# A change to a kernel

A Trainium2 kernel in raw Bass. Each change is traced through the code before it is run; then its result is given, and at the end why.

## The inputs

From the reference program:

~~~python
D_MODEL = 1024
BATCH = 1
SEQ = 512
DEPTH = 1
HEAD_DIM = 64
A_HEADS = 8
A_Q_RANK = 256
A_V_LATENT = 128
IDX_HEADS = 8
IDX_DIM = 64
B_HEADS = 8
D_FF = 2816
MAX_TOPK = 256
Q_BLOCK = 128
ROPE_THETA = 10000.0
EPS = 1e-6
A_WIDTH = A_HEADS * HEAD_DIM
B_WIDTH = B_HEADS * HEAD_DIM
IN_SPLITS = (A_Q_RANK, HEAD_DIM, A_V_LATENT, IDX_DIM, IDX_HEADS,
             B_WIDTH, B_WIDTH, B_WIDTH, D_MODEL, D_MODEL)
IN_COLS = sum(IN_SPLITS)
RET_HEADS = 8
RET_DK = 64
RET_DV = 128
DN_HEADS = 8
DN_DK = 128
DN_DV = 128
CHUNK = 128
SHORT_CONV = 4
FFN_CONV = 3
ROPE_BASE = 10000.0
GN_EPS = 1e-5
RET_QK = RET_HEADS * RET_DK
RET_V = RET_HEADS * RET_DV
DN_QK = DN_HEADS * DN_DK
DN_V = DN_HEADS * DN_DV
SPLITS = (RET_QK, RET_QK, RET_V, RET_V, DN_QK, DN_QK, DN_V, DN_V, DN_HEADS, DN_HEADS, D_MODEL, D_MODEL)
D_IN = sum(SPLITS)
DN_CONV_CH = 2 * DN_QK + DN_V
_drawn_inputs = setup_inputs
def setup_inputs(seed=0):
    out = dict(first_inputs(seed))
    for name, value in second_inputs(seed + 1).items():
        if name != "x":
            out[name + "_2"] = value
    return out
def setup_inputs(seed=0):
    import zlib
    import numpy as np
    out = dict(_drawn_inputs(seed))
    spreads = {}
    factors = {'g_ffn1': 3.939,
     'g_mix': 3.41,
     'g_cq': 6.108,
     'g_q_a': 8.0,
     'g_k_a': 8.0,
     'g_ffn2': 5.961,
     'ret_norm_g_2': 31.368,
     'dn_norm_g_2': 34.552,
     'ffn_conv_b_2': 64.0,
     'g_mix_2': 4.381,
     'g_ffn_2': 8.0}
    for name, (base, spread) in spreads.items():
        noise = np.random.default_rng([zlib.crc32(name.encode()), seed]).standard_normal(out[name].shape)
        drawn = base * np.exp(spread * noise) if base else spread * noise
        out[name] = __import__('jax').numpy.asarray(drawn.astype(out[name].dtype))
    for name, factor in factors.items():
        out[name] = (out[name] * factor).astype(out[name].dtype)
    return out
~~~

## The kernel

This version passes the check below. Parts that the changes do not touch are left out, as marked.

~~~python
import functools
import itertools
import math
import numpy as np
import concourse.bass as bass
from concourse import mybir
F32 = mybir.dt.float32
F32R = mybir.dt.float32r
I32 = mybir.dt.int32
ALU = mybir.AluOpType
ACT = mybir.ActivationFunctionType
AX = mybir.AxisListType
P = 128
T = 512
NT = T // P
D = 1024
KD = D // P
FF = 2816
KF = FF // P
HALF = 256
STEPS = FF // HALF
# ... lines 22 to 27 left out
NAMES = ['x', 'positions', 'g_ffn1', 'w1_gate', 'w1_up', 'w1_down', 'g_mix', 'w_in', 'g_cq', 'w_uq_a', 'w_q_idx',
# ... lines 29 to 32 left out
def two_blocks_kernel(nc, A, out):
# ... lines 34 to 42 left out
    def sem(name):
        return nc.alloc_semaphore(name)
# ... lines 45 to 47 left out
    xT = at("xT", [P, KD, T])
    h_hi = at("h_hi", [P, KD, T], F32R)
    h_lo = at("h_lo", [P, KD, T], F32R)
    work = at("work", [P, 4096])
    vecs = at("vecs", [P, 4, P])
    ident = at("ident", [P, P])
    ones = at("ones", [P, P])
# ... lines 55 to 57 left out
    wi_raw = at("wi_raw", [P, KD, 8])
# ... lines 59 to 61 left out
    rstat = at("rstat", [P, 64])
    eps_c, one_c = stat[:, 52:53], stat[:, 53:54]
    SCOPE = sb_next[0]
    assert SCOPE % LINE == 0
    PS = nc.alloc_psum_tensor("PS", [P, 8, 512], F32)
    G_FFN1, G_MIX, G_FFN2, G_MIX2, G_FFNB, G_RET, G_DN, G_CQ = 0, 8, 16, 24, 32, 40, 48, 49
    N_ROWS0 = 51
    def gain(base, k):
        return vecs[:, 0, base + k:base + k + 1]
    counts = [("up0", 22), ("dn0", 22), ("mid1", 10), ("merge1", 12), ("wout", 8), ("up1", 22), ("dn1", 22),
              ("ret", 12), ("merge2a", 4), ("dn", 24), ("merge2b", 4), ("wo", 8), ("up2", 22), ("dn2", 22)]
    U = {}
# ... lines 74 to 77 left out
    w_in = [sem("w_in0"), sem("w_in1")]
    w_hi = sem("w_hi")
    w_lo = sem("w_lo")
    w_used = sem("w_used")
    e_in, e_hi, e_lo = [sem("e_in0"), sem("e_in1")], sem("e_hi"), sem("e_lo")
# ... lines 83 to 85 left out
    dve_step, act_step, pool_step = sem("dve_step"), sem("act_step"), sem("pool_step")
    count = {"d": 0, "a": 0, "p": 0}
    def dve_link(ins):
        count["d"] += 1
        ins.then_inc(dve_step, 1)
        nc.vector.wait_ge(dve_step, count["d"])
# ... lines 92 to 99 left out
    def load(sp, u, slot, pieces):
        if not isinstance(u, int) or u >= 2:
            sp.wait_ge(w_lo, u - 1)
        for dst, src in pieces:
            sp.dma_start(dst, src).then_inc(w_in[slot], 16)
    def panel(sp, u, w, k0, nk, c0):
        dst = raw[:, u % 2, 0:nk * 512].rearrange("p (k c) -> p k c", k=nk)
        src = w[k0 * P:(k0 + nk) * P, c0:c0 + 512].rearrange("(k p) c -> p k c", p=P)
        h = nk // 2
        load(sp, u, u % 2, [(dst[:, 0:h], src[:, 0:h]), (dst[:, h:nk], src[:, h:nk])])
    def panel_parts(w, s, k0, c0):
        dst = raw[:, s, :].rearrange("p (k c) -> p k c", k=4)
        src = w[k0 * P:(k0 + 4) * P, c0:c0 + 512].rearrange("(k p) c -> p k c", p=P)
        return [(dst[:, k:k + 1], src[:, k:k + 1]) for k in range(4)]
    def up_parts(wg, wu, s):
        dst = raw[:, s, :].rearrange("p (k c) -> p k c", k=4)
        parts = []
        for k in (0, 2):
            for j, (w, c0) in enumerate((wg, wu)):
# ... lines 119 to 129 left out
    def early_pool(pool, stage):
        for s in range(2):
            pool.wait_ge(e_hi, 2 * EARLY.index(stage) + s + 1)
            pool.tensor_tensor(wl[:, s, EH], raw[:, s, EH], wh[:, s, EH].bitcast(F32), ALU.subtract).then_inc(e_lo, 1)
    def await_early(pe, stage):
        pe.wait_ge(e_lo, 2 * EARLY.index(stage) + 2)
    def round_unit(act, u, slot, half_u, size=2048):
        act.wait_ge(w_in[slot], 32 * (half_u + 1))
        if not isinstance(u, int) or u >= 2:
            act.wait_ge(w_used, u - 1)
        nc.scalar.activation(wh[:, slot, 0:size], raw[:, slot, 0:size], ACT.Copy).then_inc(w_hi, 1)
# ... lines 141 to 143 left out
    def lo_unit(pool, u, slot, size=2048):
        pool.wait_ge(w_hi, u + 1)
        for c in range(0, size, 1024):
            part = slice(c, c + 1024)
            ins = nc.gpsimd.tensor_tensor(wl[:, slot, part], raw[:, slot, part], wh[:, slot, part].bitcast(F32), ALU.subtract)
        ins.then_inc(w_lo, 1)
    def los(pool, u, n, size=2048):
        for j in range(u, u + n):
            lo_unit(pool, j, j % 2, size)
    def mm3(dst, sh, sl, mh, ml, start, stop):
# ... lines 154 to 166 stand in the diff
                    asides[4 * k + m]()
        ins.then_inc(w_used, 1)
        return ins
    def unit_N(pe, u, bank, k0, nk, sh, sl, first, last, ready=None, free=None, asides={}):
        pe.wait_ge(w_lo, u + 1)
        W, L = (x[:, u % 2, 0:nk * 512].rearrange("p (k c) -> p k c", k=nk) for x in (wh, wl))
        for k in range(nk):
            if ready:
                pe.wait_ge(ready[0], ready[1] + k0 + k + 1)
            for t in range(NT):
                a, b = sh[:, k0 + k, t * P:(t + 1) * P], sl[:, k0 + k, t * P:(t + 1) * P]
                dst = PS[:, bank + t, :]
                if free and k == 0:
                    pe.wait_ge(free[0], free[1] + t + 1)
                nc.tensor.matmul(dst, a, W[:, k, :], start=first and k == 0, stop=False)
                nc.tensor.matmul(dst, a, L[:, k, :], start=False, stop=False)
                ins = nc.tensor.matmul(dst, b, W[:, k, :], start=False, stop=last and k == nk - 1)
                if 4 * k + t in asides:
                    asides[4 * k + t]()
        ins.then_inc(w_used, 1)
        return ins
    crow = at("crow", [P, 4, P], offset=SCOPE)
    xnat = at("xnat", [P, NT, D], offset=SCOPE + 2048)
    posi = at("posi", [P, 2 * NT], I32, offset=SCOPE + 2048 + 16384)
# ... lines 191 to 195 left out
    consts_in, x_in, consts_set, crow_T, vecs_set, x_T, angles_set = (
        sem(s) for s in ("consts_in", "x_in", "consts_set", "crow_T", "vecs_set", "x_T", "angles_set"))
    x_ready = sem("x_ready")
    wi_set = sem("wi_set")
    N_CONST_DMAS = 12
    late_in, x_in2 = sem("late_in"), sem("x_in2")
    def start_act_queue(act):
        rows = [(0, G_FFN1, 'g_ffn1', KD), (0, G_MIX, 'g_mix', KD), (0, G_FFN2, 'g_ffn2', KD),
                (0, G_MIX2, 'g_mix_2', KD), (0, G_FFNB, 'g_ffn_2', KD), (0, G_RET, 'ret_norm_g_2', KD),
                (0, G_DN, 'dn_norm_g_2', 1), (0, G_CQ, 'g_cq', 2)]
        for tile, row, name, n in rows:
            act.dma_start(crow[row:row + n, tile, :], A[name][0].rearrange("(k p) -> k p", p=P)).then_inc(consts_in, 16)
        act.dma_start(crow[0:96, 1, :], A['dn_conv_w_2'][0].rearrange("w (k p) -> (w k) p", p=P)).then_inc(consts_in, 16)
# ... lines 209 to 221 stand in the diff
        for j in range(32):
            f = float(np.float32(np.float32(10000.0) ** (-np.float32(2 * j) / np.float32(64))))
            pool.memset(invf[:, j:j + 1], f)
        pool.memset(eps_c, EPS)
        pool.memset(one_c, 1.0)
        pool_link(pool.iota(posi[:, NT:2 * NT], pattern=[[P, NT]], base=0, channel_multiplier=1))
        pool.affine_select(out=ident[:, :], in_=ident[:, :], compare_op=ALU.not_equal, fill=1.0, base=0,
                           pattern=[[-1, P]], channel_multiplier=1).then_inc(consts_set, 1)
    def start_pe(pe):
# ... lines 231 to 244 stand in the diff
                pe.wait_ge(vecs_set, 1)
            for t in range(2 if k < KD - 1 else 0, NT):
                ins = turn(k, t)
            ins.then_inc(x_T, 1)
    def start_dve(dve):
        dve.wait_ge(crow_T, 1)
# ... lines 251 to 262 stand in the diff
        dve_link(dve.tensor_copy(posf[:, :], posi[:, :]))
        dve_link(dve.tensor_tensor(ang[:, :, :], posf[:, :].unsqueeze(2).to_broadcast([P, 2 * NT, 32]),
                                   invf[:, :].unsqueeze(1).to_broadcast([P, 2 * NT, 32]), ALU.mult))
        magic = 1.5 * 2 ** 23
        dve_link(dve.tensor_scalar(turn[:, :, :], ang[:, :, :], 1 / TWO_PI, magic, ALU.mult, ALU.add))
        dve_link(dve.tensor_scalar(turn[:, :, :], turn[:, :, :], magic, None, ALU.subtract))
# ... lines 269 to 283 left out
    H_DONE = (0, 8, 24, 32, 48)
    HF_DONE = {1: 0, 3: 8}
    NORM_AT = (80 * 1024, 0, 80 * 1024, 48 * 1024, 80 * 1024, 16 * 1024)
    nscr = [at(f"norm{n}", [P, 4, T], offset=SCOPE + o) for n, o in enumerate(NORM_AT)]
    rcol = stat[:, 48:52]
    sq_ready, sq_used, ss_ready, sd_ready, hf_ready, hi_ready, h_ready, rcol_set = (
        sem(s) for s in ("sq_ready", "sq_used", "ss_ready", "sd_ready", "hf_ready", "hi_ready", "h_ready", "rcol_set"))
    def raw_low(dve, n, k, g):
        dve.wait_ge(hi_ready, H_DONE[n] + k + 1)
        dve.scalar_tensor_tensor(h_lo[:, k, :], xT[:, k, :], gain(g, k), h_hi[:, k, :].bitcast(F32),
                                 ALU.mult, ALU.subtract).then_inc(h_ready, 1)
    def norm_act(act, n, g, u, cols):
        sq, rstd = nscr[n][:, 0:2, :], nscr[n][:, 3, :]
# ... lines 297 to 304 stand in the diff
            if k >= 2:
                act.wait_ge(sq_used, 7 * n + max(k - 2, 1))
            act.activation(sq[:, k % 2, :], xT[:, k, :], ACT.Square).then_inc(sq_ready, 1)
        rounds(act, u + 2, 1)
        act.activation(stat[:, 63:64], eps_c, ACT.Sqrt)
        act.wait_ge(ss_ready, n + 1)
        if cols:
            act.activation(rcol, PS[:, 6, 0:4], ACT.Sqrt, bias=eps_c, scale=1.0 / D)
        act.activation(rstd, PS[:, 7, :], ACT.Sqrt, bias=eps_c, scale=1.0 / D).then_inc(sd_ready, 1)
    def scaled_high(act, n, k, u):
        act.wait_ge(hf_ready, HF_DONE[n] + k + 1)
        act.wait_ge(w_used, u + 3 + k // 4)
        act.activation(h_hi[:, k, :], nscr[n][:, k % 2, :], ACT.Copy).then_inc(hi_ready, 1)
    def norm_pe(pe, n, cols):
        acc = nscr[n][:, 2, :]
        pe.wait_ge(sq_used, 7 * (n + 1))
        if cols:
            for t in range(NT):
                nc.tensor.matmul(PS[:, 6, t:t + 1], acc[:, t * P:(t + 1) * P], ones[:, 0:1], start=True, stop=True)
        nc.tensor.matmul(PS[:, 7, :], ones[:, :], acc, start=True, stop=True).then_inc(ss_ready, 1)
    def norm_dve(dve, n, g, cols):
# ... lines 326 to 332 left out
        if cols:
            dve.reciprocal(rcol, rcol).then_inc(rcol_set, 1)
        dve_link(dve.reciprocal(rstd, rstd))
    def scaled_dve(dve, n, g, a, b):
        sq, rstd = nscr[n][:, 0:2, :], nscr[n][:, 3, :]
        for k in range(a, b + 1):
            if k < b:
                if k >= 2:
                    dve.wait_ge(h_ready, H_DONE[n] + KD + k - 1)
                dve.scalar_tensor_tensor(sq[:, k % 2, :], xT[:, k, :], gain(g, k), rstd, ALU.mult, ALU.mult).then_inc(hf_ready, 1)
            if k > a:
                dve.wait_ge(hi_ready, H_DONE[n] + KD + k)
                dve.tensor_tensor(h_lo[:, k - 1, :], sq[:, (k - 1) % 2, :], h_hi[:, k - 1, :].bitcast(F32),
                                  ALU.subtract).then_inc(h_ready, 1)
# ... lines 347 to 354 left out
    up_ev, sg_ready, conv_done, prod_ready, a_hi, a_ready, dn_done = (
        sem(s) for s in ("up_ev", "sg_ready", "conv_done", "prod_ready", "a_hi", "a_ready", "dn_done"))
    gate_set, up_set = sem("gate_set"), sem("up_set")
    def up_sp(sp, f, wg, wu):
        u0 = U[f"up{f}"]
        def step(i, s):
            dst = raw[:, s, :].rearrange("p (k c) -> p k c", k=4)
            pieces = []
            for j, (w, c0) in enumerate((wg, wu)):
                src = w[s * 512:(s + 1) * 512, bass.ds(i * HALF + c0, HALF)].rearrange("(k p) c -> p k c", p=P)
                pieces.append((dst[:, :, j * HALF:(j + 1) * HALF], src))
            load(sp, u0 + 2 * i + s, s, pieces)
        if f == 0:
# ... lines 368 to 373 stand in the diff
        with sp.Fori(1, STEPS) as i:
            for s in range(2):
                step(i, s)
    def up_pool(pool, f):
        u0 = U[f"up{f}"]
        with pool.Fori(1, STEPS) as i:
            for s in range(2):
# ... lines 381 to 392 stand in the diff
        pe.wait_ge(out, b0 + 1)
        step(2, 0)
        with pe.Fori(1, STEPS // 2) as pair:
            for i, bank in ((2 * pair + 1, 4), (2 * pair + 2, 0)):
                pe.wait_ge(out, b0 + i - 1)
                step(i, bank)
    def up_act(act, f, aside=None):
        u0, b0, n = U[f"up{f}"], STEPS * f, 2 * f
# ... lines 401 to 415 left out
        def between(j, bank):
            round_unit(act, u0 + 2 * j + 3, 1, u0 // 2 + j + 1)
            evac(j, bank)
            round_unit(act, u0 + 2 * j + 4, 0, u0 // 2 + j + 2)
            high_part(j, bank)
        rounds(act, u0 + 3, 1)
        evac(0, 0)
        rounds(act, u0 + 4, 1)
# ... lines 424 to 430 left out
        def last(meanwhile=None):
# ... lines 432 to 435 left out
        return last
    def up_dve(dve, f, aside=None):
        u0, b0, n = U[f"up{f}"], STEPS * f, 2 * f
        rstd = nscr[n][:, 3, :]
        def step(j, bank, par):
            dve.wait_ge(w_used, u0 + 2 * j + 2)
            if f < 2:
                src = prod[:, par, :].rearrange("p (a b) -> p a b", a=2)
                gate = sg[:, par, :].rearrange("p (a b) -> p a b", a=2)
                both = rstd.unsqueeze(1).to_broadcast([P, 2, T])
                dve.tensor_tensor(gate, PS[:, bank:bank + 2, :], both, ALU.mult).then_inc(gate_set, 1)
                dve.tensor_tensor(src, PS[:, bank + 2:bank + 4, :], both, ALU.mult).then_inc(up_set, 1)
                dve.wait_ge(up_set, b0 + j + 1)
                dve.wait_ge(sg_ready, b0 + j + 1)
                dve.tensor_tensor(src, gate, src, ALU.mult).then_inc(up_ev, 1)
            else:
                dve.tensor_tensor(taps_in[:, :, :], PS[:, bank:bank + 4, :], rstd.unsqueeze(1).to_broadcast([P, 4, T]),
                                  ALU.mult).then_inc(up_ev, 1)
                dve.wait_ge(up_ev, b0 + j + 1)
                dve.wait_ge(a_ready, b0 + j)
                taps(dve, j)
                dve.wait_ge(sg_ready, b0 + j + 1)
                src = taps_out[:, 0:2, :]
                dve.tensor_tensor(src, src, taps_out[:, 2:4, :], ALU.mult).then_inc(prod_ready, 1)
            dve.wait_ge(a_hi, b0 + j + 1)
            dve.tensor_tensor(act_lo[:, bass.ds(2 * j, 2), :], src, act_hi[:, bass.ds(2 * j, 2), :].bitcast(F32),
                              ALU.subtract).then_inc(a_ready, 1)
        step(0, 0, 0)
        if aside:
            aside(dve)
        with dve.Fori(0, STEPS // 2) as pair:
            i = 2 * pair + 1
            step(i, 4, 1)
            step(i + 1, 0, 0)
    tap_a, tap_b = sem("tap_a"), sem("tap_b")
# ... lines 471 to 488 left out
    def down_sp(sp, stage, w, steps, following=None):
        u0 = U[stage]
        def step(i):
            for s in range(2):
                pieces = [(raw[:, s, c:c + 512], w[bass.ds((2 * i + s) * P, P), c:c + 512]) for c in (0, 512)]
                load(sp, u0 + 2 * i + s, s, pieces)
        step(0)
        if following:
            sp.wait_ge(w_hi, u0 + 1)
            early_sp(sp, following)
        with sp.Fori(1, steps) as i:
            step(i)
    def down_act(act, stage, steps, before=None):
        u0 = U[stage]
        def rnd(i):
            for s in range(2):
                round_unit(act, u0 + 2 * i + s, s, u0 // 2 + i, 1024)
        if before:
            round_unit(act, u0 + 1, 1, u0 // 2, 1024)
            if stage in NEXT:
                before()
                rnd(1)
            else:
                before(lambda: rnd(1))
# ... lines 513 to 527 left out
    def down_pe(pe, stage, order, steps, mh, ml, ready, banks, free):
        u0 = U[stage]
        def step(i, first=False, last=False):
            if callable(ready):
                ready(i)
            else:
                pe.wait_ge(ready[0], ready[1] + i + 1)
            for s, n in itertools.product(range(2), range(KD)):
                m = banks[n] if first and s == 0 else n
                if n == 0:
                    pe.wait_ge(w_lo, u0 + 2 * i + s + 1)
                if first and s == 0 and n in free:
                    pe.wait_ge(*free[n])
                ins = mm3(PS[:, m, :], wh[:, s, m * P:(m + 1) * P], wl[:, s, m * P:(m + 1) * P],
                          mh[:, bass.ds(2 * i + s, 1), :].rearrange("p a b -> p (a b)"),
                          ml[:, bass.ds(2 * i + s, 1), :].rearrange("p a b -> p (a b)"),
                          first and s == 0, last and s == 1)
                if n == KD - 1:
                    ins.then_inc(w_used, 1)
                elif last and s == 1:
                    ins.then_inc(dn_done, 1)
        step(0, first=True)
        with pe.Fori(1, steps - 1) as i:
            step(i)
        step(steps - 1, last=True)
    def residual(dve, stage, order, steps, scale, m):
# ... lines 554 to 557 left out
        dve.scalar_tensor_tensor(xT[:, m, :], PS[:, m, :], scale, xT[:, m, :], ALU.mult, ALU.add).then_inc(x_ready, 1)
    def down_dve(dve, stage, order, steps, scale, g):
        for m in range(KD + 4):
            if m < KD:
                residual(dve, stage, order, steps, scale, m)
            if m >= 4:
                raw_low(dve, order + 1, m - 4, g)
# ... lines 565 to 576 left out
    lg, pr, pT = stack(R1, ("lg", [P, 2, T], F32), ("pr", [P, 3, T], F32), ("pT", [P, NT, 512], F32))
# ... lines 578 to 588 left out
    stage_b = at("stage_b", [P, 2, T], offset=Y_A + 10240)
    stage_a = at("stage_a", [P, 2, T], offset=R1 + 20480)
# ... lines 591 to 597 left out
    (m1_consts, m1_dma, wi_mm, wi_ev, cqn_set, cq_T, cq_s, kd_set, kd_T, qa_set, qa_T, qi_set, qi_T, m1_sd, m1_act) = (
        sem("m1_" + s) for s in "consts dma wi_mm wi_ev cqn_set cq_T cq_set kd_set kd_T qa_set qa_T qi_set qi_T sd act".split())
    M1_ACT = "pn wiT cq_hi qb0 qb1 qb2 qb3 kT qa_sq lat wv0 wv1 wv2 wv3 kb qi qa vb".split()
    def by_act(name):
        return m1_act, M1_ACT.index(name) + 1
    b_z, b_ln, b_sp, b_spm, b_acc, b_exp, b_am, b_pv, b_hi, b_lo = (
# ... lines 604 to 610 stand in the diff
    k_in, k_hi, k_lo = sem("k_in"), sem("k_hi"), sem("k_lo")
    fl_out = [sem("fl_out0"), sem("fl_out1")]
    u1 = U["mid1"]
    def bcast_h(table, heads):
        return table.unsqueeze(2).to_broadcast([P, NT, heads, 32])
    def rotate(link, src, dst, heads, cs, sn):
# ... lines 617 to 624 left out
        link(v.tensor_tensor(dst[:, :, :, 0:32], a, b, ALU.subtract))
        v.tensor_tensor(a, x1, s, ALU.mult)
        link(v.tensor_tensor(b, x2, c, ALU.mult))
        return v.tensor_tensor(dst[:, :, :, 32:64], a, b, ALU.add)
    um = U["merge1"]
    GATES, JOBS = 2 * KD, 4 * KD
# ... lines 631 to 636 stand in the diff
    def unit_of(j):
        return um + (j // 2 if j < GATES else GATES // 2 + (j - GATES) // 4)
    def ends_unit(j):
# ... lines 640 to 646 stand in the diff
            return w_used, unit_of(j) + 1
        return fl_mm, sum(not ends_unit(i) for i in range(j + 1))
    def ended(step):
        a, b = sum(STEPS1[:step]), sum(STEPS1[:step + 1])
        ends = list(itertools.accumulate(products(j) for j in range(JOBS)))
        return [j for j in range(JOBS) if a < ends[j] <= b]
    def fill(pe, n):
        for _ in range(n):
            at_mm["n"] += 1
            ends = list(itertools.accumulate(products(j) for j in range(JOBS)))
            j = next(j for j in range(JOBS) if ends[j] >= at_mm["n"])
            k = at_mm["n"] - 1 - (ends[j] - products(j))
            u = unit_of(j)
# ... lines 660 to 667 stand in the diff
                    pe.wait_ge(a_lg, 8 * NT)
                if GATES + 3 <= j < GATES + KD:
                    pe.wait_ge(g_mul, j - GATES - 2)
                if j == GATES + KD:
                    pe.wait_ge(a_ylo, 8)
                if j >= GATES + KD + 5:
                    pe.wait_ge(g_mul, j - GATES - 4)
            if j < GATES:
                c, cols, mh, ml = j % 2, HALF, h_hi, h_lo
            else:
                c, cols, (mh, ml) = j % 4, 512, ((yb_hi, yb_lo) if j < GATES + KD else (ya_hi, ya_lo))
            at_k = slice(k * cols + c * P, k * cols + (c + 1) * P)
            ins = mm3(PS[:, bank_of(j), :], wh[:, u % 2, at_k], wl[:, u % 2, at_k], mh[:, k, :], ml[:, k, :],
# ... lines 681 to 683 left out
                    ins.then_inc(w_used, 1)
                else:
                    ins.then_inc(fl_mm, 1)
    def gate_copy(eng, copy, j):
# ... lines 688 to 694 stand in the diff
        for j in ended(step):
            if 10 <= j < GATES:
                gate_copy(act, act_copy, j)
                if ends_unit(j):
                    rounds(act, unit_of(j) + 2, 1)
    def merge1_sp(sp):
        w = A['w_in'][0]
        for v in range(12):
            u = um + v
            if v < GATES // 2:
# ... lines 705 to 708 left out
            else:
                panel(sp, u, A['w_o_b' if v < 10 else 'w_o_a'][0], 0, 4, 512 * (v % 2))
            if 2 <= v < 3 + GATES // 2:
                for j in range(max(2 * v - 5, 0), min(2 * v - 3, GATES)):
                    sp.wait_ge(fl_ev, j + 1)
                    sp.dma_start(gates[j], (stage_b if j < 10 else stage_a)[:, j % 2, :]).then_inc(fl_out[j % 2], 16)
# ... lines 715 to 720 left out
        for par in range(2):
            sp.wait_ge(fl_out[par], 8 * GATES)
# ... lines 723 to 726 left out
    def mid1_sp(sp):
        w = A['w_in'][0]
        for u, c0 in ((u1, 0), (u1 + 2, 520), (u1 + 6, 1032), (u1 + 8, 1544)):
            if u == u1 + 6:
                panel(sp, u1 + 4, A['w_uq_a'][0], 0, 2, 0)
                panel(sp, u1 + 5, A['w_q_idx'][0], 0, 2, 0)
# ... lines 733 to 744 left out
    def mid1_pool(pool):
        pool.wait_ge(x_ready, KD * 2)
# ... lines 747 to 752 left out
        pool.wait_ge(late_in, 32)
        fold_gain(pool, wi_g, fold_i, wi_raw, 8, G_MIX).then_inc(wi_set, 1)
# ... lines 755 to 757 left out
        pool.tensor_tensor(wl[:, 0, EH], raw[:, 0, EH], wh[:, 0, EH].bitcast(F32), ALU.subtract).then_inc(k_lo, 1)
# ... lines 759 to 761 left out
        pool.wait_ge(h_ready, H_DONE[1] + KD + 1)
        pool.tensor_tensor(qbT[:, :, :], qbT[:, :, :], nscr[1][:, 3, :].unsqueeze(1).to_broadcast([P, 4, T]), ALU.mult).then_inc(qb_set, 1)
        los(pool, um, 1)
        for i in range(1, NT):
            pool.wait_ge(a_rused, 8 * i)
# ... lines 767 to 786 left out
    wi_T = sem("wi_turned")
    wi_g, fold_i = stack(Y_B + 8192, ("wi_g", [P, KD, 32], F32), ("fold_i", [P, 32], F32))
    def fold_gain(pool, wg, fold, w, n, g):
        pool.memset(wg[:, :, n:32], 0.0)
        pool_link(pool.tensor_tensor(fold[:, :], ident[:, 0:32], ident[:, 32:64], ALU.add))
        for c in (64, 96):
            pool_link(pool.tensor_tensor(fold[:, :], fold[:, :], ident[:, c:c + 32], ALU.add))
        return pool.tensor_tensor(wg[:, :, 0:n], w[:, :, :], vecs[:, 0, g:g + KD].unsqueeze(2).to_broadcast([P, KD, n]), ALU.mult)
    def narrow_product(wg, bank):
        for k in range(KD):
            j = 32 * (k % 4)
            ins = nc.tensor.matmul(PS[j:j + 32, bank, :], wg[:, k, :], xT[:, k, :], start=k < 4, stop=k >= 4, skip_group_check=True)
# ... lines 799 to 803 left out
    def mid1_pe(pe):
        await_early(pe, "dn0")
        unit_N(pe, u1, 0, 0, 4, h_hi, h_lo, True, False, (h_ready, H_DONE[1]))
        unit_N(pe, u1 + 1, 0, 4, 4, h_hi, h_lo, False, True, (h_ready, H_DONE[1]), asides={7: lambda: norm_pe(pe, 1, True)})
        pe.wait_ge(sd_ready, 2)
        def turn_cq():
            pe.wait_ge(*by_act("pn"))
            pe.wait_ge(cqn_set, 1)
            for k in range(2):
                for t in range(NT):
                    ins = pe.transpose(PS[:, k, t * P:(t + 1) * P], pn[:, t, k * P:(k + 1) * P], ident[:, :])
# ... lines 815 to 838 left out
        unit_T(pe, u1 + 7, 1, 4, 4, 4, h_hi, h_lo, False, True, (h_ready, H_DONE[1] + KD),
               asides={6: lambda: turn_latent(pe), 10: lambda: head_values(pe)})
# ... lines 841 to 855 left out
    def head_values(pe):
        pe.wait_ge(wuv_in, 16)
# ... lines 858 to 879 left out
    def index_act(act):
        n = 0
        act.wait_ge(w_used, u1 + 10)
        for i in range(1, NT):
            for h in range(8):
                act.wait_ge(a_dot, n + 1)
                if n >= 2:
                    act.wait_ge(a_rused, n - 1)
# ... lines 888 to 896 left out
    def index_dve(dve):
        n = 0
        for i in range(1, NT):
            s = score[:, soff[i]:soff[i + 1]]
            for h in range(8):
# ... lines 902 to 905 left out
                else:
                    dve.wait_ge(a_rused, n)
                    ins = dve.scalar_tensor_tensor(s, lgi[:, n % 2, 0:(i + 1) * P], w, s, ALU.mult, ALU.add)
                ins.then_inc(a_rused, 1)
# ... lines 910 to 966 left out
    def stick_act(act):
        rounds(act, um + 1, 1)
        for p in range(4):
            act.wait_ge(b_z, p + 1)
            for h in (2 * p, 2 * p + 1):
# ... lines 972 to 975 left out
                act_link(act.activation(e, e, ACT.Exp, scale=-1.0))
# ... lines 977 to 989 left out
    def stick_dve(dve):
# ... lines 991 to 996 left out
        def low(p):
            dve.wait_ge(b_hi, p + 1)
            dve.tensor_tensor(yb_lo[:, p, :], PS[:, 6, :], yb_hi[:, p, :].bitcast(F32), ALU.subtract).then_inc(b_lo, 1)
# ... lines 1000 to 1010 left out
    LAG, GS = 2, 8 * NT
    def sparse_pe(pe):
        pe.wait_ge(b_exp, 8)
        for g in range(GS + LAG + 3):
            if g < GS:
                if g % 2 == 0:
                    i, S = g // 8, (g // 8 + 1) * P
                    if g:
                        pe.wait_ge(a_lg, g)
                    for h in (g % 8, g % 8 + 1):
                        r = PER * (h % 2)
                        nc.tensor.matmul(PS[:, h % 2, 0:S], qaT[r:r + PER, h // 2, i * P:(i + 1) * P],
                                         kaT[r:r + PER, 0:S], start=True, stop=True).then_inc(a_lgm, 1)
# ... lines 1024 to 1038 left out
            if 0 <= n < GS:
                i, h = n // 8, n % 8
                pe.wait_ge(a_pr, n + 1)
                for j in range(i + 1):
                    ins = pe.transpose(PS[:, 2 + j, (h % 4) * P:(h % 4 + 1) * P], pr[:, n % 3, j * P:(j + 1) * P], ident[:, :])
# ... lines 1044 to 1047 left out
    def sparse_act(act):
        for g in range(GS + LAG + 3):
            if g < GS:
                S = (g // 8 + 1) * P
                act.wait_ge(a_lg, g + 1)
                if g >= 3:
# ... lines 1054 to 1059 stand in the diff
                if n >= 4:
                    act.wait_ge(a_o, n // 4)
                act.activation(pT[:, 0:n // 8 + 1, :], PS[:, 2:3 + n // 8, :], ACT.Copy).then_inc(a_pTev, 1)
            if n >= 5 and n % 4 == 1:
                quad = n // 4 - 1
                act.wait_ge(a_o, quad + 1)
                act.activation(quad_of_y(ya_hi, quad), PS[:, 6, 0:256].rearrange("p (a b) -> p a b", a=2),
                               ACT.Copy).then_inc(a_yhi, 1)
            gate_out(act, 1 + g)
            if g in (GS, GS + 1):
                gate_sigmoid(act, g - GS, sig_b)
# ... lines 1071 to 1083 stand in the diff
                chosen = drop[:, soff[i]:soff[i + 1]] if i else lower[:, :]
                dve.wait_ge(a_lgm, g + 1)
                if g >= 2:
                    dve.wait_ge(a_exp, g - 1)
                dve_link(dve.tensor_tensor_reduce(out=lg[:, g % 2, 0:S], in0=PS[:, g % 2, 0:S], in1=chosen, scale=1.0,
# ... lines 1089 to 1094 stand in the diff
                for m in (1, 2, 3):
                    branch_b(dve, m)
            if n >= 5 and n % 4 == 1:
                quad = n // 4 - 1
                if quad == 0:
# ... lines 1100 to 1102 left out
                dve.tensor_tensor(quad_of_y(ya_lo, quad), PS[:, 6, 0:256].rearrange("p (a b) -> p a b", a=2),
                                  quad_of_y(ya_hi, quad).bitcast(F32), ALU.subtract).then_inc(a_ylo, 1)
    kd = work[:, 2048:3072].rearrange("p (t c) -> p t c", t=NT)
    def mid1_act(act):
        act.wait_ge(x_ready, KD * 2)
        act.dma_start(gq[:, :], A['g_q_a'][0].partition_broadcast(P)).then_inc(m1_dma, 16)
        act.dma_start(gk[:, :], A['g_k_a'][0].partition_broadcast(P)).then_inc(m1_dma, 16)
        act.dma_start(wuv[:, :, :], A['w_uv_a'][0].rearrange("h c d -> c h d")).then_inc(wuv_in, 16)
# ... lines 1111 to 1113 left out
        for t in range(NT):
            ins = act.activation(pn[:, t, :], PS[:, t, :], ACT.Copy, scale=rcol[:, t:t + 1])
# ... lines 1116 to 1122 left out
        for k in range(2):
            ins = act.activation(cq_hi[:, k, :], PS[:, k, :], ACT.Copy, scale=gain(G_CQ, k))
# ... lines 1125 to 1128 left out
        for m in range(4):
            act.activation(qbT[:, m, :], PS[:, 4 + m, :], ACT.Copy, scale=PER ** -0.5).then_inc(m1_act, 1)
# ... lines 1131 to 1160 left out
        act.activation(qaT[:, :, :], PS[:, 4:8, :], ACT.Copy, scale=PER ** -0.5).then_inc(m1_act, 1)
    def mid1_dve(dve):
# ... lines 1163 to 1170 left out
        dve_link(dve.reciprocal(stat[:, 0:8], stat[:, 0:8]))
# ... lines 1172 to 1177 left out
        for j, c0 in enumerate((256, 448)):
# ... lines 1179 to 1187 left out
        for k in range(2):
            ins = dve.scalar_tensor_tensor(cq_lo[:, k, :], PS[:, k, :], gain(G_CQ, k), cq_hi[:, k, :].bitcast(F32),
                                           ALU.mult, ALU.subtract)
# ... lines 1191 to 1203 left out
        dve_link(dve.reciprocal(stat[:, 8:40], stat[:, 8:40]))
# ... lines 1205 to 1215 left out
    def branch_b(dve, m):
        j = GATES + m
        dve.wait_ge(g_sig, m // 4 + 1)
        dve.wait_ge(*job_done(j))
        dve.tensor_tensor(sig_b[:, m, :], sig_b[:, m, :], PS[:, bank_of(j), :], ALU.mult).then_inc(g_mul, 1)
# ... lines 1221 to 1233 left out
    def merge1_dve(dve):
        for m in range(4, KD):
            branch_b(dve, m)
        for m in range(KD + 1):
            if m < KD:
# ... lines 1239 to 1241 left out
                dve.tensor_tensor(sig_a[:, m, :], sig_a[:, m, :], PS[:, bank_of(j), :], ALU.mult).then_inc(g_mul, 1)
                dve.wait_ge(g_mul, KD + m + 1)
                dve.tensor_tensor(sig_a[:, m, :], sig_a[:, m, :], sig_b[:, m, :], ALU.add).then_inc(g_sum, 1)
            if m:
                dve.wait_ge(g_hi, m)
                dve.tensor_tensor(mg_lo[:, m - 1, :], sig_a[:, m - 1, :], mg_hi[:, m - 1, :].bitcast(F32),
                                  ALU.subtract).then_inc(mg_ready, 1)
# ... lines 1249 to 1271 left out
    (r2_dma, rq_set, rq_T, rq_ev, rk_set, rk_T, rk_ev, rv_ev, wb_set, ba_mm, ba_ev, rg_ev, r_sc, r_dec,
     r_sT, r_out, r_var, r_sd, r_on, r_T, r_y, r_hi, r_lo, p_sig, p_sp, p_ln, p_g, p_G, p_Gn, p_eG, p_done, diff_set,
     lv_set) = (
        sem("r_" + s) for s in ("dma rq_set rq_T rq_ev rk_set rk_T rk_ev rv_ev wb ba_mm ba_ev rg_ev sc dec sT out var "
# ... lines 1276 to 1305 left out
    def wide_out(act, q, bank):
# ... lines 1307 to 1310 left out
        act.activation(stage2[s % 2][:, :], PS[:, bank, :], ACT.Copy).then_inc(fl_ev, 1)
    def wide_store(sp, o):
        for s in (2 * o - KD, 2 * o - KD + 1):
            sp.wait_ge(fl_ev, GATES + s + 1)
# ... lines 1315 to 1335 left out
    def ret_pool(pool):
        pool.wait_ge(x_ready, KD * 4)
# ... lines 1338 to 1365 left out
    ba_cp, ba_T = sem("ba_copied"), sem("ba_turned")
    def ret_pe(pe):
# ... lines 1368 to 1394 left out
        for p in range(4):
# ... lines 1396 to 1403 left out
            if p == 0:
                pe.wait_ge(p_g, 1)
                nc.tensor.matmul(PS[:, 2, 0:32], upto[:, :], small[:, 32:64], start=True, stop=True)
                nc.tensor.matmul(PS[:, 2, 32:64], ones[:, :], small[:, 32:64], start=True, stop=True).then_inc(p_G, 1)
# ... lines 1408 to 1440 left out
    def ret_act(act):
        act.wait_ge(x_ready, KD * 4)
        act.dma_start(wb_raw[:, :, :], A['w_in_2'][0, :, 7168:7184].rearrange("(k p) c -> p k c", p=P)).then_inc(r2_dma, 16)
        act.dma_start(alog, A['dn_a_log_2'][0].partition_broadcast(P)).then_inc(r2_dma, 16)
        act.dma_start(dtb, A['dn_dt_bias_2'][0].partition_broadcast(P)).then_inc(r2_dma, 16)
# ... lines 1446 to 1456 left out
        for k in range(4):
            act.wait_ge(rk_T, k + 1)
            act.activation(rkT[:, k, :], PS[:, 4 + k, :], ACT.Copy, scale=PER ** -0.5).then_inc(rk_ev, 1)
# ... lines 1460 to 1469 left out
        act_link(act.activation(kdf, kdf, ACT.Exp, scale=-1.0))
# ... lines 1471 to 1495 left out
    def ret_decay(act, h):
        if h >= 2:
            act.wait_ge(r_sT, h - 1)
        act.activation(dec[:, h % 2, :], diff[:, :], ACT.Exp, scale=loggam[h]).then_inc(r_dec, 1)
# ... lines 1500 to 1591 left out
    def ret_low(dve, h):
        dve.wait_ge(r_hi, h + 1)
        dve.tensor_tensor(yr_lo[:, h, :], rgT[:, h, :], yr_hi[:, h, :].bitcast(F32), ALU.subtract).then_inc(r_lo, 1)
# ... lines 1595 to 1598 left out
    M1_copied, br_ready, gd_in = sem("M1_copied"), sem("br_ready"), sem("gd_in")
# ... lines 1600 to 1628 left out
        for m, bank in ((1, 5), (2, 6), (3, 7), (0, 2)):
# ... lines 1630 to 1655 left out
    def merge2b_load(act):
        for par in range(2):
            act.wait_ge(fl_out[par], 8 * GATES + 8 * GATES)
        for dst, first, done in ((sig_r, 0, g_in), (sig_d, KD, gd_in)):
            for n in range(2):
                act.dma_start(dst[:, 4 * n:4 * n + 4, :],
                              gates2[first + 4 * n:first + 4 * n + 4].rearrange("k p t -> p k t")).then_inc(done, 16)
# ... lines 1663 to 1678 left out
    def merge2b_dve(dve):
# ... lines 1680 to 1684 left out
        for n in range(2):
# ... lines 1686 to 1689 left out
            for m in range(4 * n, 4 * n + 5):
# ... lines 1691 to 1693 left out
                if m > 4 * n:
                    dve.wait_ge(g_hi, KD + m)
                    dve.tensor_tensor(ml2[:, m - 1, :], sig_d[:, m - 1, :], mh2[:, m - 1, :].bitcast(F32),
                                      ALU.subtract).then_inc(br_ready, 1)
# ... lines 1698 to 1711 left out
    v_conv = sem("dn_v_conv")
    attn_set, attn_T, attn_ev = sem("dn_attn_set"), sem("dn_attn_turned"), sem("dn_attn_copied")
    passed = {e: sem("dn_" + e) for e in POINTS}
    d_scaled = sem("dn_scaled")
    d_X, d_Xm, d_TU, d_Um, d_wS, d_vn, d_kv, d_S = (sem("dn_" + x) for x in "X Xm TU Um wS vn kv S".split())
# ... lines 1717 to 1775 left out
    def delta_pe(pe):
        mm = nc.tensor.matmul
        for pp in range(4):
# ... lines 1779 to 1821 left out
            await_point(pe, "dve", pp, "A")
# ... lines 1823 to 1827 left out
            pe.wait_ge(fl_ev, GATES + q - KD + 1)
            wide_mm(pe, q + 2, 2, 0, KD)
            turn_v(pe, pp, 6)
            pe.wait_ge(fl_ev, GATES + q - KD + 2)
# ... lines 1832 to 1912 left out
            await_point(pe, "dve", pp, "on")
# ... lines 1914 to 1936 left out
    def next_panel(pe, pp, n):
        mh, ml = (h_hi, h_lo) if pp < 3 else (do_hi, do_lo)
        for _ in range(n):
# ... lines 1940 to 1947 left out
            if s < 2:
                pe.wait_ge(fl_ev, GATES + 4 * pp + 3 + s)
# ... lines 1950 to 2042 left out
    def delta_dve(dve):
        tt = nc.vector.tensor_tensor
        for pp in range(4):
# ... lines 2046 to 2079 left out
            await_point(dve, "dve", pp, "A")
# ... lines 2081 to 2098 left out
            for l, b in enumerate(LEVELS):
# ... lines 2100 to 2110 left out
                for e in range(2):
                    dve.wait_ge(d_TU, n + e + 1)
                    part = slice(e * 256, (e + 1) * 256)
                    first, second = halves(Tc[:, part], b)[0], halves(Uc[:, part], b)[1]
                    t_bank, u_bank = tu_banks(l, e)
                    tt(first, first, PS[:, t_bank, 0:128].rearrange("p (g r) -> p g r", r=b), ALU.subtract)
                    tt(second, second, PS[:, u_bank, 0:128].rearrange("p (g r) -> p g r", r=b), ALU.subtract).then_inc(d_Um, 1)
# ... lines 2118 to 2127 left out
            for c in range(NT):
                if c:
                    for e in range(2):
                        dve.wait_ge(d_wS, 2 * (3 * pp + c - 1) + e + 1)
                        tt(tile_of(wX, e, c), tile_of(wX, e, c), PS[:, 6 + e, 0:P], ALU.subtract).then_inc(d_vn, 1)
# ... lines 2133 to 2156 left out
    f_mul, f_high, f_out = (sem("f_" + s) for s in "mul high out".split())
# ... lines 2158 to 2161 left out
    def last_down_pe(pe):
        u0 = U["dn2"]
# ... lines 2164 to 2176 left out
        def step(i, ts=range(NT)):
            pe.wait_ge(a_ready, 2 * STEPS + i + 1)
            for s in range(2):
                pe.wait_ge(w_lo, u0 + 2 * i + s + 1)
                for t in ts:
                    for c in range(2):
                        ins = products(i, s, t, c)
                if ts[-1] != 3 or len(ts) == NT:
                    ins.then_inc(w_used, 1)
# ... lines 2186 to 2195 left out
        for s, t in ((0, 0), (0, 1), (0, 2), (1, 0), (0, 3), (1, 1), (1, 2), (1, 3)):
            if t == 0:
                pe.wait_ge(w_lo, u0 + 2 * i + s + 1)
# ... lines 2199 to 2202 left out
    def final_act(act):
# ... lines 2204 to 2213 left out
        act.activation(outn[:, 3, 0:SHARE], PS[:, 6, 0:SHARE], ACT.Copy, scale=rcol[:, 3:4]).then_inc(hf_ready, 1)
# ... lines 2215 to 2218 left out
    def final_dve(dve):
# ... lines 2220 to 2224 left out
        for t in range(NT):
# ... lines 2226 to 2228 left out
            dve.reciprocal(rcol[:, t:t + 1], rcol[:, t:t + 1]).then_inc(rcol_set, 1)
# ... lines 2230 to 2235 left out
    def final_sp(sp):
        o = out[0].rearrange("(t p) d -> p t d", p=P)
        sp.wait_ge(w_used, U["dn2"] + 2 * (STEPS - 2))
        sp.dma_start(grow[:, :], A['g_final_2'].partition_broadcast(P)).then_inc(grow_in, 16)
# ... lines 2240 to 2248 left out
    with nc.Block() as block:
        @block.sync
        def _(sp):
# ... lines 2252 to 2267 left out
        def _(pool):
# ... lines 2269 to 2287 left out
        def _(act):
# ... lines 2289 to 2310 left out
        def _(dve):
# ... lines 2312 to 2335 left out
        def _(pe):
# ... lines 2337 to 2373 left out
~~~

## The check

Each version is built for the chip and then run in the instruction-level simulator with its race detector on. The run must end, and the outputs must be finite and agree with the reference within bounds. A version can fail by a data race, a semaphore race, a deadlock, NaN or inf, wrong values, a read of memory that it has not written, or a refusal by the build. The simulator fills memory that was never written with NaN and refuses most reads of bytes that still belong to an earlier tile.

## Change 1, to the kernel above

~~~diff
--- before.py
+++ after.py
@@ -154,13 +154,15 @@
         nc.tensor.matmul(dst, sh, mh, start=start, stop=False)
         nc.tensor.matmul(dst, sh, ml, start=False, stop=False)
         return nc.tensor.matmul(dst, sl, mh, start=False, stop=stop)
-    def unit_T(pe, u, slot, bank, k0, nk, mh, ml, first, last, ready=None, asides={}):
+    def unit_T(pe, u, slot, bank, k0, nk, mh, ml, first, last, ready=None, asides={}, free=None):
         pe.wait_ge(w_lo, u + 1)
         W, L = (x[:, slot, 0:nk * 512].rearrange("p (k c) -> p k c", k=nk) for x in (wh, wl))
         for k in range(nk):
             if ready:
                 pe.wait_ge(ready[0], ready[1] + k0 + k + 1)
             for m in range(4):
+                if free and k == 0:
+                    pe.wait_ge(free, m + 1)
                 ins = mm3(PS[:, bank + m, :], W[:, k, m * P:(m + 1) * P], L[:, k, m * P:(m + 1) * P],
                           mh[:, k0 + k, :], ml[:, k0 + k, :], first and k == 0, last and k == nk - 1)
                 if 4 * k + m in asides:
@@ -209,13 +211,14 @@
         act.dma_start(crow[0:88, 2, :], A['ffn_conv_w_2'][0, 0:2].rearrange("w (k p) -> (w k) p", p=P)).then_inc(consts_in, 16)
         act.dma_start(crow[0:44, 3, :], A['ffn_conv_w_2'][0, 2:3].rearrange("w (k p) -> (w k) p", p=P)).then_inc(consts_in, 16)
         act.dma_start(crow[44:88, 3, :], A['ffn_conv_b_2'][0].rearrange("(k p) -> k p", p=P)).then_inc(consts_in, 16)
-        act.dma_start(wi_raw[:, :, :], A['w_in'][0, :, 512:520].rearrange("(k p) c -> p k c", p=P)).then_inc(late_in, 16)
-        with nc.allow_non_contiguous_dma("512 positions, token on partition"):
-            act.dma_start(posi[:, 0:NT], A['positions'][0].rearrange("(t p) -> p t", p=P)).then_inc(late_in, 16)
     def start_sp(sp):
         xs = A['x'][0].rearrange("(t p) d -> p t d", p=P)
         for t in range(NT):
             sp.dma_start(xnat[:, t, :], xs[:, t, :]).then_inc(x_in if t < 2 else x_in2, 16)
+    def late_sp(sp):
+        sp.dma_start(wi_raw[:, :, :], A['w_in'][0, :, 512:520].rearrange("(k p) c -> p k c", p=P)).then_inc(late_in, 16)
+        with nc.allow_non_contiguous_dma("512 positions, token on partition"):
+            sp.dma_start(posi[:, 0:NT], A['positions'][0].rearrange("(t p) -> p t", p=P)).then_inc(late_in, 16)
     def start_pool(pool):
         pool.memset(ident[:, :], 0.0)
         pool.memset(ones[:, :], 1.0)
@@ -231,14 +234,16 @@
         def turn(k, t):
             return pe.transpose(PS[:, k, t * P:(t + 1) * P], xnat[:, t, k * P:(k + 1) * P], ident[:, :])
         pe.wait_ge(consts_set, 1)
+        for _ in range(14):
+            nc.tensor.matmul(PS[:, 6, 0:P], ones[:, :], ones[:, :], start=True, stop=True)
+        pe.wait_ge(consts_in, 16 * N_CONST_DMAS)
+        for tile, n in enumerate((N_ROWS0, 96, 88, 88)):
+            ins = pe.transpose(PS[:, 7, tile * P:tile * P + n], crow[0:n, tile, :], ident[0:n, 0:n])
+        ins.then_inc(crow_T, 1)
         pe.wait_ge(x_in, 32)
         for t in range(2):
             for k in range(KD - 1):
                 turn(k, t)
-        pe.wait_ge(consts_in, 16 * N_CONST_DMAS)
-        for tile, n in enumerate((N_ROWS0, 96, 88, 88)):
-            ins = pe.transpose(PS[:, 7, tile * P:tile * P + n], crow[0:n, tile, :], ident[0:n, 0:n])
-        ins.then_inc(crow_T, 1)
         pe.wait_ge(x_in2, 32)
         for k in range(KD):
             if k == KD - 1:
@@ -251,12 +256,18 @@
         for tile, n in enumerate((N_ROWS0, 96, 88, 88)):
             ins = dve.tensor_copy(vecs[:, tile, 0:n], PS[:, 7, tile * P:tile * P + n])
         ins.then_inc(vecs_set, 1)
-        for k in range(KD + 3):
+        def turned(k):
+            dve.wait_ge(x_T, k + 1)
+            dve.tensor_copy(xT[:, k, :], PS[:, k, :]).then_inc(x_ready, 1)
+        turned(0)
+        dve.wait_ge(hi_ready, 1)
+        dve.scalar_tensor_tensor(h_lo[:, 0, :], PS[:, 0, :], gain(G_FFN1, 0), h_hi[:, 0, :].bitcast(F32),
+                                 ALU.mult, ALU.subtract).then_inc(h_ready, 1)
+        for k in range(1, KD + 2):
             if k < KD:
-                dve.wait_ge(x_T, k + 1)
-                dve.tensor_copy(xT[:, k, :], PS[:, k, :]).then_inc(x_ready, 1)
+                turned(k)
             if k >= 3:
-                raw_low(dve, 0, k - 3, G_FFN1)
+                raw_low(dve, 0, k - 2, G_FFN1)
     def angles_dve(dve):
         dve.wait_ge(late_in, 32)
         dve.wait_ge(consts_set, 1)
@@ -297,8 +308,13 @@
         size = 1024 if n else 2048
         rounds(act, u, 1, size)
         for k in range(KD):
-            act.wait_ge(x_ready, KD * n + k + 1)
-            act.activation(h_hi[:, k, :], xT[:, k, :], ACT.Copy, scale=gain(g, k)).then_inc(hi_ready, 1)
+            if n == 0 and k == 0:
+                act.wait_ge(vecs_set, 1)
+                act.wait_ge(x_T, 1)
+                act.activation(h_hi[:, 0, :], PS[:, 0, :], ACT.Copy, scale=gain(g, 0)).then_inc(hi_ready, 1)
+            else:
+                act.wait_ge(x_ready, KD * n + k + 1)
+                act.activation(h_hi[:, k, :], xT[:, k, :], ACT.Copy, scale=gain(g, k)).then_inc(hi_ready, 1)
             if k == 3:
                 rounds(act, u + 1, 1, size)
         for k in range(KD):
@@ -368,6 +384,7 @@
             step(0, 0)
             start_sp(sp)
             step(0, 1)
+            late_sp(sp)
         else:
             for s in range(2):
                 load(sp, u0 + s, s, up_parts(wg, wu, s)[0:2])
@@ -381,12 +398,12 @@
                 lo_unit(pool, u0 + 2 * i + s, s)
     def up_pe(pe, f):
         u0, b0, n = U[f"up{f}"], STEPS * f, 2 * f
-        def step(i, bank, fresh=None, asides={}):
-            unit_T(pe, u0 + 2 * i, 0, bank, 0, 4, h_hi, h_lo, True, False, fresh)
+        def step(i, bank, fresh=None, asides={}, free=None):
+            unit_T(pe, u0 + 2 * i, 0, bank, 0, 4, h_hi, h_lo, True, False, fresh, free=free)
             unit_T(pe, u0 + 2 * i + 1, 1, bank, 4, 4, h_hi, h_lo, False, True, fresh, asides)
         if f:
             await_early(pe, ("wout", "wo")[f - 1])
-        step(0, 0, (h_ready, H_DONE[n]), {7: lambda: norm_pe(pe, n, False)})
+        step(0, 0, (h_ready, H_DONE[n]), {7: lambda: norm_pe(pe, n, False)}, free=None if f else x_ready)
         pe.wait_ge(sd_ready, n + 1)
         step(1, 4)
         out = up_set if f < 2 else up_ev
@@ -604,7 +621,7 @@
         sem("b_" + s) for s in "z ln sp spm acc exp am pv hi lo".split())
     a_dot, a_relu, a_causal, a_lg, a_lgm, a_exp, a_pr, a_pT, a_pTev, lat_T, wv_mm, a_o, a_yhi, a_ylo = (
         sem("a_" + s) for s in "dot relu causal lg lgm exp pr pT pTev latT wv o yhi ylo".split())
-    a_rused, wuv_in = sem("a_rused"), sem("wuv_in")
+    a_rused, wuv_in, a_rec = sem("a_rused"), sem("wuv_in"), sem("a_rec")
     g_sig, g_mul, g_sum, g_hi, mg_ready, g_in = (sem("g_" + s) for s in "sig mul sum hi ready in".split())
     fl_mm, fl_ev = sem("fl_mm"), sem("fl_ev")
     qb_set = sem("qb_scaled")
@@ -631,6 +648,7 @@
     AHEAD, STICK, LATE = 4, (4, 6, 2, 4), 4
     SPARSE = 4 * [2, 1, 2, 1, 2] + 4 * [1, 1, 2] + [4, 4, 8, 4, 12]
     STEPS1 = [8 + AHEAD + 4 * sum(STICK) + LATE] + SPARSE
+    SPARE = (10, 12)
     at_mm = {"n": 0}
     def products(j):
         return 8 if j < GATES else 4
@@ -640,7 +658,7 @@
         return j + 1 == JOBS or unit_of(j + 1) != unit_of(j)
     def bank_of(j):
         if j < GATES:
-            return 7
+            return 5 if j in SPARE else 7
         return (7, 0, 1)[(j - GATES) % 3] if j < GATES + KD else 2 + (j - GATES - KD) % 5
     def job_done(j):
         if ends_unit(j):
@@ -660,8 +678,9 @@
             if k == 0:
                 if j == 0 or ends_unit(j - 1):
                     pe.wait_ge(w_lo, u + 1)
-                if 1 <= j <= GATES:
-                    pe.wait_ge(fl_ev, j)
+                before = [i for i in range(min(j, GATES)) if bank_of(i) == bank_of(j)]
+                if j <= GATES and before:
+                    pe.wait_ge(fl_ev, before[-1] + 1)
                 if j == GATES:
                     pe.wait_ge(b_lo, 4)
                 if j == GATES + 1:
@@ -688,7 +707,7 @@
         eng.wait_ge(*job_done(j))
         if j >= 2:
             eng.wait_ge(fl_out[j % 2], 16 * (j // 2))
-        copy((stage_b if j < 10 else stage_a)[:, j % 2, :], PS[:, 7, :]).then_inc(fl_ev, 1)
+        copy((stage_b if j < 10 else stage_a)[:, j % 2, :], PS[:, bank_of(j), :]).then_inc(fl_ev, 1)
     def act_copy(dst, src):
         return nc.scalar.activation(dst, src, ACT.Copy)
     def gate_out(act, step):
@@ -1054,6 +1073,11 @@
                     act.wait_ge(a_pT, g - 2)
                 act.activation(pr[:, g % 3, 0:S], lg[:, g % 2, 0:S], ACT.Exp, bias=rstat[:, 32 + g % 2:33 + g % 2],
                                accum_out=rstat[:, 48 + g % 3:49 + g % 3]).then_inc(a_exp, 1)
+            if 1 <= g <= GS:
+                m = g - 1
+                S = (m // 8 + 1) * P
+                act.wait_ge(a_rec, g)
+                act.activation(pr[:, m % 3, 0:S], pr[:, m % 3, 0:S], ACT.Copy, scale=rstat[:, 38 + m % 2:39 + m % 2]).then_inc(a_pr, 1)
             n = g - LAG
             if 0 <= n < GS and n % 4 == 3:
                 act.wait_ge(a_pT, n + 1)
@@ -1071,13 +1095,6 @@
     def sparse_dve(dve):
         for g in range(GS + LAG + 3):
             n = g - LAG
-            if 0 <= n < GS:
-                S = (n // 8 + 1) * P
-                dve.wait_ge(a_exp, n + 1)
-                if n:
-                    dve.wait_ge(a_pr, n)
-                dve_link(dve.reciprocal(rstat[:, 38:39], rstat[:, 48 + n % 3:49 + n % 3]))
-                dve.tensor_scalar(pr[:, n % 3, 0:S], pr[:, n % 3, 0:S], rstat[:, 38:39], None, ALU.mult).then_inc(a_pr, 1)
             if g < GS:
                 i = g // 8
                 S = (i + 1) * P
@@ -1089,6 +1106,12 @@
                                                   scalar=TAKEN, op0=ALU.add, op1=ALU.max, accum_out=rstat[:, 52 + g % 2:53 + g % 2]))
                 dve.tensor_scalar(rstat[:, 32 + g % 2:33 + g % 2], rstat[:, 52 + g % 2:53 + g % 2], -1.0, None,
                                   ALU.mult).then_inc(a_lg, 1)
+            if 1 <= g <= GS:
+                dve.wait_ge(a_exp, g)
+                if g >= 3:
+                    dve.wait_ge(a_pr, g - 2)
+                m = g - 1
+                dve.reciprocal(rstat[:, 38 + m % 2:39 + m % 2], rstat[:, 48 + m % 3:49 + m % 3]).then_inc(a_rec, 1)
             if n == GS:
                 branch_b(dve, 0)
             if n == GS + 1:
~~~

### Trace

1. Hunks in order.
- unit_T gains `free`: PE waits `free >= m+1` at k=0, banks bank+m.
- The wi_raw and posi DMAs (late_in) move from the ACT queue to `late_sp` on SP.
- start_pe: 14 matmuls of ones into PS[:,6,0:128]; crow transposes (bank 7, crow_T) move ahead of the x turns.
- start_dve: `turned(k)`; h_lo[0] is computed from PS[:,0,:]; raw_low index k-2.
- norm_act: for n=0, k=0 ACT reads PS[:,0,:] after vecs_set and x_T.
- up_sp calls late_sp after step(0,1).
- up_pe passes `free=x_ready` for f=0.
- New semaphore a_rec.
- SPARE=(10,12); bank_of gives 5 for those jobs.
- fill waits fl_ev for the previous job in the same bank.
- gate_copy reads PS[:,bank_of(j),:].
- sparse_act scales pr with rstat[:,38+m%2] after a_rec, increments a_pr.
- sparse_dve loses the scale block and gains the reciprocal block (a_exp, a_pr, a_rec).

2. The warm matmuls. Is `ones` written? start_pool does `pool.memset(ones[:, :], 1.0)` before the affine_select that increments consts_set, and PE waits `consts_set >= 1`. The operands are fp32 [128,128] in SBUF and the output is 128 columns of bank 6. The later `turn(6, t)` is also a PE instruction, and the Trainium skill (PSUM — Partial Sum Buffer) states that matmuls start and complete in program order. No other engine touches bank 6 before x_T reaches 7.

3. The crow transposes. They write bank 7 after consts_in reaches 16*12=192. The ACT queue keeps 8+1+3=12 DMAs on consts_in, which agrees with N_CONST_DMAS. DVE reads bank 7 after crow_T while PE turns into banks 0 to 6. The turns for k=7 still follow `pe.wait_ge(vecs_set, 1)`. Bank 7 stays ordered.

4. late_sp. posi lies at SCOPE+18432, past xnat (SCOPE+2048, 16384 bytes). Readers wait `late_in, 32` in angles_dve and mid1_pool, and two DMAs give 32. SP reaches late_sp after step(0,0) and step(0,1), whose u is 0 and 1, so `load` makes no w_lo wait. The DMAs issue without depending on their readers.

5. Bank 0 at the start. PE increments x_T to 1 after turn(0,2) and turn(0,3). Readers of bank 0 after that:
- DVE: `dve.wait_ge(x_T, 1)`, then `tensor_copy(xT[:, 0, :], PS[:, 0, :])`, incrementing x_ready.
- ACT: `act.wait_ge(vecs_set, 1)`, `act.wait_ge(x_T, 1)`, then `activation(h_hi[:, 0, :], PS[:, 0, :], ...)`, incrementing hi_ready.

Does any wait order these two reads? The new ACT branch drops the x_ready wait, so ACT does not follow the DVE copy. `turned(0)` stands before `dve.wait_ge(hi_ready, 1)`, so the DVE copy does not follow ACT. Before the loop, ACT runs `rounds(act, u, 1, size)` for u=0, which waits only on w_in[0]. vecs_set comes from DVE instructions that precede turned(0). Both engines are therefore released by the same value of x_T and read the whole of bank 0 on all 128 partitions. The Trainium skill (PSUM — Partial Sum Buffer) states that two engines on one bank and quadrant at once raise a collision, a ScalarE read against a VectorE read included. This pair is unordered by the printed lines on every schedule: a PSUM bank conflict.

6. The rest of the start. The scalar_tensor_tensor on PS[:,0,:] follows hi_ready >= 1, so it is ordered after the ACT read. It has one PSUM tensor input, and h_hi is in SBUF, so it is legal. Its scalar gain(G_FFN1,0) is in vecs, written by DVE itself; ACT waited vecs_set and DVE waits hi_ready, which orders it. The loop runs k=1..9: turned(1..7), raw_low for 1..7 at k=3..9. h_ready totals 1+7=8, matching H_DONE[1]=8. raw_low(1) waits hi_ready 2, which needs x_ready 2 from turned(1), issued earlier. No cycle forms.

7. PE overwriting banks 0 to 3 in step(0,0). At k=0 PE waits h_ready 1, which follows the last DVE read and the ACT read of bank 0. For m=0..3 it waits x_ready 1..4, and turned(m) gives m+1, so each bank is copied out first. The second unit_T at k0=4 waits h_ready 5..8. Later, ACT's Square of xT[:,0,:] follows its own wait on x_ready 2 at k=1, which covers turned(0).

8. The fl_ev waits, with GATES=16.
- j=10 (bank 5): `before` is empty, no wait.
- j=11 (bank 7): last is 9, waits 10.
- j=12 (bank 5): last is 10, waits 11.
- j=13: last is 11, waits 12.
- j=14 waits 14, j=15 waits 15, j=16 (bank 7) waits 16.

fl_ev counts copies in job order only if copies 0..9 finish before copy 10. Copies 10..15 are on ACT. The caller for j<10 is left out. Job 10 no longer waits fl_ev 10, but gate_copy(10) waits fl_out[0] >= 80, the store of job 8, and not copy 9. If copy 9 is on another engine, the value 10 could come from copy 10 or copy 9, a possible semaphore race met long after step 5.

9. Bank 5 in sparse_pe. The transposes write PS[:,2+j] for j in range(i+1), so bank 5 only at i=3 (n>=24). STEPS1[0]=8+4+64+4=80 products, which is jobs 0..9. SPARSE starts 2,1,2,1,2: job 10 ends at step 5, job 11 at step 10, job 12 at step 15. ACT copies job 12 at g=14. PE's transpose at n=24 waits a_pr 25, now incremented by ACT at g=25, after that copy in ACT's FIFO queue. The last use of bank 5 in the stick stage is in lines left out.

10. The moved scale. At g, DVE waits a_exp >= g (exp of m=g-1 done) and writes rstat[38+m%2]. At g>=3 it waits a_pr >= g-2, the scale of m-2, which last read that column. ACT at g issues exp(g), waits a_rec >= g, and scales pr[m%3]. For g=1: from ACT, DVE needs exp(0) only; ACT needs a_lg 2 and a_rec 1, both from DVE g=1. For g=32: reciprocal of m=31 waits a_exp 32 and a_pr 30; a_pr totals 32. rstat[48+g%3] is rewritten by exp(g) after ACT waited a_rec g-1 at g-1, which covers the reciprocal of g-3. pr[g%3] reuse waits a_pT g-2. PE at g waits a_pr g-1, given by ACT at g-1. No cycle appears. Whether column 39 has another user is in lines left out.

11. Weighing. No build refusal shows in the new operands. The unordered ACT and DVE reads of bank 0 in step 5 are certain from the printed waits and occur in the first stage. The fl_ev doubt of step 8 is only possible and comes much later. The forecast is a data race by PSUM bank conflict on bank 0.

Verdict before the run: it fails with a data race (chance of passing: 27 in 100).

### Result

The version failed with a data race.

~~~text
PsumBankConflict: PSUM bank conflict (core 0): Activation READ(PS) and the earlier DVE READ(PS) both use PSUM bank 0, partitions 0-31, and nothing orders them: the earlier instruction is DVE instruction #5 and engine Activation is only synchronized with DVE instructions through #4.
Prior Instruction I-3190 : DVE TensorCopy wait:S[x_T]>=1 out=[dt.float32@xT_52_set:[[4096, 128], [1, 512]]] in=[dt.float32@PS_set:[[4096, 128], [1, 512]]]  update:S[x_ready]++1
Current Instruction I-1497 : ACT Activation wait:S[x_T]>=1 out=[dt.float32r@h_hi_53_set:[[4096, 128], [1, 512]]] in=[dt.float32@PS_set:[[4096, 128], [1, 512]], 0, dt.float32@vecs_56_set:[[512, 128], [1, 1]], 0] func=ActivationFunctionType.Copy  update:S[hi_ready]++1
~~~

## Trying a fix

Step 5: I-3190 is DVE's TensorCopy in `turned(0)`, I-1497 ACT's `h_hi[:, 0, :]` activation, both released by `x_T` 1. The repair can order one read after the other; `hi_ready` already follows ACT's direct read, so placing the copy behind that wait preserves the early read.

~~~diff
--- before.py
+++ after.py
@@ -260,6 +260,6 @@
             dve.wait_ge(x_T, k + 1)
             dve.tensor_copy(xT[:, k, :], PS[:, k, :]).then_inc(x_ready, 1)
+        dve.wait_ge(hi_ready, 1)
         turned(0)
-        dve.wait_ge(hi_ready, 1)
         dve.scalar_tensor_tensor(h_lo[:, 0, :], PS[:, 0, :], gain(G_FFN1, 0), h_hi[:, 0, :].bitcast(F32),
                                  ALU.mult, ALU.subtract).then_inc(h_ready, 1)
~~~

ACT reads bank 0 first; both DVE reads then follow `hi_ready` 1. ACT's first read needs only `w_in`, `vecs_set` and `x_T`, so the moved copy makes no cycle. `x_ready` and `h_ready` keep their totals, and PE still waits for both before overwriting bank 0. The remaining risk is a hidden fault in left-out lines: an earlier reader of bank 5, another user of `rstat` column 39, or the order of `fl_ev` increments. Passing is more likely than not. Chance of passing: 73 in 100.

The patched version passed the check.

The run confirms that ordering the two reads clears the message and that no further fault shows in this check; the patched version was not run on a chip. The patch cures the fault and keeps ACT's direct read of bank 0. It gives up the overlap of that read with `turned(0)`, which now stands behind `hi_ready` 1. The later DVE copies already stood behind that wait in the failing version. The hunks for `SPARE` and `a_rec` passed only together with the rest, so neither is proven alone.

## Why change 1 failed

The deciding rule is from the Trainium skill (PSUM — Partial Sum Buffer): two engines must not access one bank and quadrant at once, reads against reads included. Before the change, DVE alone read bank 0 here, and ACT took its operand from `xT[:, 0, :]` in SBUF after `x_ready`.

A chip would be harmed whenever the two reads overlap in time (not run): by that page the run ends with status 1004, and colliding readers mostly get wrong data.

The trace in hindsight. Step 5 decided it. Steps 8, 9 and 10 rested partly on left-out lines: the caller of `gate_copy` for j < 10, the last use of bank 5 in the stick stage, other users of `rstat` column 39. The failing run stopped before them. The patch does not touch the code that they treat, so the patched version keeps it, and the check raised no `fl_ev` semaphore race, no bank 5 conflict and no fault at `rstat` column 39 there. That settles those doubts for the simulator only.

To carry over. When a change moves a ScalarE or VectorE read from an SBUF copy to the PSUM bank it was copied from, list every access, read or write, that another engine makes to that bank in the same 32-partition quadrants, and check that a semaphore wait orders it against the moved read. Waiting on the same producer count does not order two readers.
